# A change to a kernel

A Trainium2 kernel in Tile. Each change is traced through the code before it is run; then its result is given, and at the end why.

## The inputs

From the reference program:

~~~python
D_MODEL = 1024
BATCH = 1
SEQ = 512
DEPTH = 1
D_MIX = D_MODEL
D_CONV = D_MIX // 2
D_ATTN = D_MIX - D_CONV
HEAD_DIM = 64
N_HEADS = D_ATTN // HEAD_DIM
CONV_KERNEL = 31
DILATED_BRANCHES = ((128, 1), (512, 4), (2048, 16))
ROPE_THETA = 10000.0
N_EXPERTS = 32
TOP_K = 4
D_FF = D_MODEL
SWIGLU_LIMIT = 7.0
SWIGLU_ALPHA = 1.702
EXPERT_BLOCK = 128
LN_EPS = 1e-5
DEEPNORM_ALPHA = float((2 * DEPTH) ** 0.25)
DEEPNORM_BETA = float((8 * DEPTH) ** -0.25)
D_IN_PROJ = 2 * D_CONV + 3 * D_ATTN
kernel_name = "hymba_conformer_dilated_moe_deepnorm"
_drawn_inputs = setup_inputs
def setup_inputs(seed: int = 0) -> dict:
    key = jax.random.key(seed)
    ks = jax.random.split(key, 24)
    def nrm(k, shape, scale):
        return jax.random.normal(k, shape, jnp.float32) * scale
    L = DEPTH
    w_in = nrm(ks[2], (L, D_MODEL, D_IN_PROJ), D_MODEL ** -0.5)
    v_scale = jnp.concatenate([jnp.ones((D_IN_PROJ - D_ATTN,), jnp.float32),
                               jnp.full((D_ATTN,), DEEPNORM_BETA, jnp.float32)])
    w_in = w_in * v_scale
    positions = jnp.broadcast_to(jnp.arange(SEQ, dtype=jnp.int32), (BATCH, SEQ))
    return {
        "x": nrm(ks[0], (BATCH, SEQ, D_MODEL), 1.0),
        "positions": positions,
        "w_in": w_in,
        "conv_w": nrm(ks[3], (L, CONV_KERNEL, D_CONV), CONV_KERNEL ** -0.5),
        "conv_b": nrm(ks[4], (L, D_CONV), 0.02),
        "conv_ln_g": 1.0 + nrm(ks[5], (L, D_CONV), 0.02),
        "conv_ln_b": nrm(ks[6], (L, D_CONV), 0.02),
        "conv_pw_w": nrm(ks[7], (L, D_CONV, D_CONV), D_CONV ** -0.5 * DEEPNORM_BETA),
        "conv_pw_b": nrm(ks[8], (L, D_CONV), 0.02),
        "w_out": nrm(ks[9], (L, D_MIX, D_MODEL), D_MIX ** -0.5 * DEEPNORM_BETA),
        "ln1_g": 1.0 + nrm(ks[10], (L, D_MODEL), 0.02),
        "ln1_b": nrm(ks[11], (L, D_MODEL), 0.02),
        "router_w": nrm(ks[12], (L, D_MODEL, N_EXPERTS), D_MODEL ** -0.5),
        "router_b": nrm(ks[13], (L, N_EXPERTS), 0.01),
        "exp_w_gate": nrm(ks[14], (L, N_EXPERTS, D_MODEL, D_FF), D_MODEL ** -0.5),
        "exp_b_gate": nrm(ks[15], (L, N_EXPERTS, D_FF), 0.02),
        "exp_w_up": nrm(ks[16], (L, N_EXPERTS, D_MODEL, D_FF), D_MODEL ** -0.5),
        "exp_b_up": nrm(ks[17], (L, N_EXPERTS, D_FF), 0.02),
        "exp_w_down": nrm(ks[18], (L, N_EXPERTS, D_FF, D_MODEL), D_FF ** -0.5 * DEEPNORM_BETA),
        "exp_b_down": nrm(ks[19], (L, N_EXPERTS, D_MODEL), 0.02),
        "ln2_g": 1.0 + nrm(ks[20], (L, D_MODEL), 0.02),
        "ln2_b": nrm(ks[21], (L, D_MODEL), 0.02),
    }
def setup_inputs(seed=0):
    import zlib
    import numpy as np
    out = dict(_drawn_inputs(seed))
    spreads = {}
    factors = {'conv_b': 6.098,
     'conv_ln_g': 4.778,
     'conv_ln_b': 8.0,
     'conv_pw_b': 4.698,
     'router_b': 2.929,
     'exp_b_gate': 8.0,
     'exp_b_up': 8.0,
     'exp_b_down': 6.497,
     'ln2_g': 2.95,
     'ln2_b': 2.748}
    for name, (base, spread) in spreads.items():
        noise = np.random.default_rng([zlib.crc32(name.encode()), seed]).standard_normal(out[name].shape)
        drawn = base * np.exp(spread * noise) if base else spread * noise
        out[name] = __import__('jax').numpy.asarray(drawn.astype(out[name].dtype))
    for name, factor in factors.items():
        out[name] = (out[name] * factor).astype(out[name].dtype)
    return out
~~~

## The kernel

This version passes the check below. Parts that the changes do not touch are left out, as marked.

~~~python
import math
from contextlib import ExitStack
import concourse.bass as bass
import concourse.tile as tile
from concourse import mybir
from concourse.bass import ds
from concourse._compat import with_exitstack
F32 = mybir.dt.float32
F32R = mybir.dt.float32r
BF = mybir.dt.bfloat16
I32 = mybir.dt.int32
U32 = mybir.dt.uint32
AF = mybir.ActivationFunctionType
OP = mybir.AluOpType
AX = mybir.AxisListType
T, D, H, E, NE, TOPK = 512, 1024, 8, 64, 32, 4
TT, KT = T // 128, D // 128
DC = 512
KW = 31
EPS = 1e-5
ALPHA = float(2.0 ** 0.25)
# ... lines 22 to 24 left out
def plan():
    by = {n: [p for p in range(1, NE) if NBLK[p] == n] for n in (4, 3, 2, 1)}
    units = {4: [[p] for p in by[4]], 6: [by[3][i:i + 2] for i in range(0, len(by[3]), 2)], 2: [[p] for p in by[2]]}
    seq, work = [0], 4
    while any(units.values()):
        mean = sum(NBLK) / NE
        pick = min((n for n in units if units[n]),
                   key=lambda n: abs(work + n - mean * (len(seq) + len(units[n][0]))))
        seq += units[pick].pop(0)
        work += pick
    seq += by[1]
    rows, n = [], 0
    for p in seq:
# ... lines 38 to 44 stand in the diff
    c = np.zeros((128, CN), np.float32)
    p = np.arange(128)
# ... lines 47 to 54 stand in the diff
    c[:, C_QOFF] = p // 32 - 4
    c[:, C_P1] = p + 1
    c[:, C_EID] = p % 32
    c[:, C_KEYC] = 31 - p % 32 + BIG * (p % 32 == 0)
    c[:, C_KEYR:C_KEYR + 32] = 31 - np.arange(32) + BIG * (np.arange(32) == 0)
    c[:, C_HI:C_HI + 4] = 128 * np.arange(4)
    c[:, C_CAP:C_CAP + 32] = 32 * np.array(NBLK)
    return c
@with_exitstack
def tile_layer(ctx: ExitStack, tc: tile.TileContext, x, positions, w_in, conv_w, conv_b, conv_ln_g,
               conv_ln_b, conv_pw_w, conv_pw_b, w_out, ln1_g, ln1_b, router_w, router_b, exp_w_gate,
               exp_b_gate, exp_w_up, exp_b_up, exp_w_down, exp_b_down, ln2_g, ln2_b, cst_d, out,
               stop=None, dbg=None):
# ... lines 68 to 74 stand in the diff
    ctx.enter_context(tc.manual_schedule())
    stream, got = [], {}
    def win(name, c0):
        def f():
            t = wpool.tile([128, KT, 512], F32, name="wt")
            SP.dma_start(t, w_in[0, :, c0:c0 + 512].rearrange("(k p) f -> p k f", p=128))
            got[name] = t
        return f
    def wpw():
        t = wpool.tile([128, 4, 512], F32, name="wt")
        SP.dma_start(t, conv_pw_w[0].rearrange("(k p) f -> p k f", p=128))
        got["pw"] = t
    def wout(i):
        def f():
            t = wpool.tile([128, 4, 1024], F32, name="wt")
# ... lines 90 to 96 stand in the diff
    size = {"a": NW, "b": NWB}
    def advance(ring=None):
        if ring:
            freed[ring] += 1
        while nxt[0] < len(stream):
            r, f = stream[nxt[0]]
            if made[r] - freed[r] >= size[r]:
                break
            f()
            made[r] += 1
            nxt[0] += 1
    cst = per.tile([128, CN], F32, name="cst")
    S.dma_start(cst, cst_d)
    acc = per.tile([128, TT, D], F32, name="acc")
    for tt in range(TT):
        SP.dma_start(acc[:, tt], x[0, tt * 128:(tt + 1) * 128, :])
    advance()
# ... lines 114 to 125 stand in the diff
    fw = fr.enter_context(tc.tile_pool(name="fwork", bufs=2))
    pg = fr.enter_context(tc.tile_pool(name="pg", bufs=3, space=PSUM))
# ... lines 128 to 152 stand in the diff
    for cpart in (6.28125, 0.0019350051879882812, 3.0199159819540e-07):
# ... lines 154 to 333 stand in the diff
            V.tensor_tensor(cv[:, c], cv[:, c], rs, OP.mult)
            S.activation(u[:, c, 0:T], cv[:, c], AF.Silu, bias=cT[:, c, KW + 2:KW + 3], scale=cT[:, c, KW + 1:KW + 2])
            yield
        for o in range(4):
            ps = pg.tile([128, T], F32, name="pgt")
            for k in range(4):
# ... lines 340 to 347 stand in the diff
        st = fw.tile([128, 16], F32, name="lst")
# ... lines 349 to 356 stand in the diff
            V.scalar_tensor_tensor(z[:, c], acc[:, tt, c], ALPHA, ps, op0=OP.mult, op1=OP.add)
            V.bn_stats(st[:, hf * 6:hf * 6 + 6], z[:, c])
        V.bn_aggr(st[:, 12:14], st[:, 0:12])
        S.activation(st[:, 14:15], st[:, 13:14], AF.Sqrt, bias=epsc)
        V.reciprocal(st[:, 14:15], st[:, 14:15])
        V.scalar_tensor_tensor(z, z, st[:, 12:13], g1, op0=OP.subtract, op1=OP.mult)
        zv = z.rearrange("p (b q c) -> p q b c", b=8, q=4)
        bv = b1.rearrange("p (b q c) -> p q b c", b=8, q=4)
        for q in range(4):
            V.scalar_tensor_tensor(acc[:, tt, q * 256:(q + 1) * 256].rearrange("p (b c) -> p b c", b=8),
# ... lines 367 to 397 stand in the diff
                m = hf * 4 + j
                P.transpose(pt[:, j], acc[:, tt, m * 128:(m + 1) * 128], ident)
            if hf:
                S.activation(rT[:, 4:8], pt, AF.Copy)
            else:
                V.tensor_copy(rT[:, 0:4], pt)
        ps = pS.tile([128, 512], F32, name="ps")
        for m in range(8):
            P.matmul(ps[:, 0:NE], rT[:, m], rw[:, m], start=(m == 0), stop=(m == 7))
        L = fw.tile([128, NE], F32, name="L")
        V.tensor_tensor(L, ps[:, 0:NE], rb, OP.add)
        v8 = fw.tile([128, 8], F32, name="v8")
        V.max(v8, L)
        i8 = fw.tile([128, 8], U32, name="i8")
        V.max_index(i8, v8, L)
        sm = fw.tile([128, 16], F32, name="sm")
        V.tensor_scalar(sm[:, 0:1], v8[:, 0:1], -1.0, None, op0=OP.mult)
        S.activation(sm[:, 4:8], v8[:, 0:4], AF.Exp, bias=sm[:, 0:1], accum_out=sm[:, 1:2])
        V.tensor_copy(sm[:, 8:12], i8[:, 0:4])
# ... lines 417 to 437 stand in the diff
    for tt in range(TT):
        for _ in outp(tt):
            pass
        if tt:
            router(tt - 1)
    advance("a")
    advance("a")
    if stop == "front":
        SP.dma_start(dbg["x1"].rearrange("(t p) d -> p t d", p=128), acc)
        fr.close()
        return
    router(TT - 1)
    pc = pg.tile([128, 64], F32, name="pgt")
    for tt in range(TT):
        P.matmul(pc[:, 0:NE], onesb, MG[:, tt, 0], start=(tt == 0), stop=(tt == TT - 1))
    for tt in range(TT):
        P.matmul(pc[:, NE:NE + 1], mrep[:, tt].rearrange("p a e -> p (a e)"), onesb[:, 0:1], start=(tt == 0),
                 stop=(tt == TT - 1))
    key = fp.tile([128, 3 * NE], F32, name="key")
    V.scalar_tensor_tensor(key[:, 0:NE], pc[:, 0:NE], 32.0, cst[:, C_KEYR:C_KEYR + NE], op0=OP.mult, op1=OP.add)
    V.scalar_tensor_tensor(key[:, 64:65], pc[:, NE:NE + 1], 32.0, cst[:, C_KEYC:C_KEYC + 1], op0=OP.mult, op1=OP.add)
    V.tensor_scalar(key[:, NE:2 * NE], key[:, 0:NE], key[:, 64:65], 0.0, op0=OP.is_gt, op1=OP.add,
# ... lines 460 to 466 stand in the diff
    eidb = fp.tile([128, 1], BF, name="eidb")
    V.tensor_copy(eidb, cst[:, C_EID:C_EID + 1])
    pe = pS.tile([128, 512], F32, name="ps")
    P.matmul(pe[0:1, 0:NE], eidb[0:NE], perm[0:NE], start=True, stop=True)
    eidf = per.tile([1, NE], F32, name="eidf")
    V.tensor_copy(eidf, pe[0:1, 0:NE])
    eidi = per.tile([1, NE], I32, name="eidi")
    V.tensor_copy(eidi, eidf)
    pp = pg.tile([128, TT, 4, NE], F32, name="pgt")
# ... lines 476 to 482 stand in the diff
    for tt in range(TT):
        P.matmul(pr[:, tt], tri, mp[:, tt], start=True, stop=(tt == 0))
# ... lines 485 to 525 stand in the diff
    mw = mo.enter_context(tc.tile_pool(name="mw", bufs=2))
    gd = mo.enter_context(tc.tile_pool(name="gd", bufs=4, space=PSUM))
    cb = mo.enter_context(tc.tile_pool(name="cb", bufs=3, space=PSUM))
    sl = mo.enter_context(tc.tile_pool(name="sl", bufs=1, space=PSUM))
    iota1 = cst[:, C_IOTA1:C_IOTA1 + T]
    i1b = mw.tile([128, 128], BF, name="i1b", bufs=1)
    V.tensor_copy(i1b, cst[:, C_IOTA1:C_IOTA1 + 128])
    def expert_loads(tag, e):
        def gu_piece(c):
            def f():
                ei = e()
                t = wpool.tile([128, 2, 2, D], F32, name="wt")
                for gu, src in enumerate((exp_w_gate, exp_w_up)):
                    SP.dma_start(t[:, :, gu], src[0, ei, c * 256:(c + 1) * 256, :].rearrange(
                        "e (k p) f -> p (e k) f", p=128))
                got[tag, "gu", c] = t
            return f
        def dn_piece(c):
            def f():
                ei = e()
                t = wpb.tile([128, 4, D], F32, name="wb")
                SP.dma_start(t, exp_w_down[0, ei, c * 512:(c + 1) * 512, :].rearrange(
                    "e (k p) f -> p (e k) f", p=128))
                got[tag, "dn", c] = t
            return f
        return [("a", gu_piece(c)) for c in range(4)] + [("b", dn_piece(c)) for c in range(2)]
    def slots(g, members, rank, auxp):
        oh = mw.tile([128, TT, 128], BF, name="oh")
# ... lines 554 to 560 left out
        ps = sl.tile([128, 32], F32, name="sl")
        for tt in range(TT):
            P.matmul(ps[:, 0:2], oh[:, tt], auxp(members[0][0], tt)[:, 0:2], start=(tt == 0), stop=(tt == TT - 1))
        for p, r0, nr, b0 in members:
            for r in range(r0, r0 + nr):
                for tt in range(TT):
                    for q in range(4):
                        P.matmul(ps[q * 32:(q + 1) * 32, 4 + 5 * r:9 + 5 * r], oh[:, tt, r * 32:(r + 1) * 32], auxp(p, tt),
                                 start=(tt == 0), stop=(tt == TT - 1))
        ss = mw.tile([128, 32], F32, name="ss")
# ... lines 571 to 573 left out
        tk = mw.tile([128, 16], F32, name="tk", bufs=4)
        V.tensor_tensor(tk[:, 0:1], ss[:, 0:1], ss[:, 1:2], OP.add)
        V.tensor_tensor(tk[:, 4:4 + used], sv[:, :, 0], sv[:, :, 1], OP.add)
# ... lines 577 to 585 left out
    def xpose(st):
        st["xT"] = mw.tile([128, 4, 8, 32], F32, name="xTg")
        n = st["used"]
        V.transpose(st["xT"][:, 0:n].rearrange("p r b t -> p (r b t)"), st["xg"][:, 0:n].rearrange("p r c -> p (r c)"))
    def swiglu(st, r, ps):
# ... lines 591 to 594 left out
        sg = mw.tile([128, 256], F32, name="sg")
        V.tensor_scalar(gm, ps[:, 0], LIMIT, None, op0=OP.min)
        S.activation(sg, gm, AF.Sigmoid, scale=SALPHA)
        V.tensor_scalar(um, ps[:, 1], LIMIT, -LIMIT, op0=OP.min, op1=OP.max)
        V.scalar_tensor_tensor(um, um, 1.0, gm, op0=OP.add, op1=OP.mult)
        V.scalar_tensor_tensor(um, um, st["tk"][:, 8 + r:9 + r], sg, op0=OP.mult, op1=OP.mult)
        V.transpose(st["hT"][:, r].rearrange("p b t -> p (b t)"), um)
    def expert(tag, rows, sel, fill):
        ps = [gd.tile([128, 2, 256], F32, name="gd") for _ in rows]
# ... lines 604 to 618 left out
        units, i = [], 0
# ... lines 620 to 641 left out
        for u_, (st, r, n) in enumerate(units):
# ... lines 643 to 648 left out
            else:
                for q in range(4):
                    S.activation(y[r * 32:r * 32 + 32, q * 256:(q + 1) * 256], d[q * 32:q * 32 + 32, 0:256], AF.Copy)
    def combine(st):
        y, n = st["y"], st["used"]
        cg = mw.tile([128, T], F32R, name="cg", bufs=1)
        V.tensor_scalar(cg, iota1, st["tk"][:, 0:1], None, op0=OP.is_equal)
        if n < 4:
            V.memset(y[n * 32:128], 0.0)
        yh = mw.tile([128, D], F32R, name="yh", bufs=1)
        yl = mw.tile([128, D], F32R, name="yl", bufs=1)
        V.tensor_copy(yh, y)
        V.tensor_tensor(yl, y, yh.bitcast(F32), OP.subtract)
        for tt in range(TT):
            for hf in range(2):
                c = slice(hf * 512, (hf + 1) * 512)
                ps = cb.tile([128, 512], F32, name="cb")
                P.matmul(ps, cg[:, tt * 128:(tt + 1) * 128], yh[:, c], start=True, stop=False)
                P.matmul(ps, cg[:, tt * 128:(tt + 1) * 128], yl[:, c], start=False, stop=True)
                V.tensor_tensor(acc[:, tt, c], acc[:, tt, c], ps, OP.add)
            yield
    order, ngrp = plan()
    members = [[] for _ in range(ngrp)]
    for p, rows in order:
        for b, (g, r) in enumerate(rows):
# ... lines 674 to 676 left out
            else:
                members[g].append((p, r, 1, b))
    def place_expert(p):
        reg = []
        def f():
            if not reg:
                reg.append(SP.value_load(eidi[0:1, p:p + 1], min_val=0, max_val=NE - 1) if p else 0)
            return ds(reg[0], 1)
        return f
    for p, rows in order:
        stream += expert_loads(p, place_expert(p))
    advance()
    GS, combs = {}, []
    def need(g):
        if g < ngrp and g not in GS:
            GS[g] = slots(g, members[g], lambda p, tt: rk1[:, tt, p:p + 1], lambda p, tt: aux[:, tt, p])
    def fill():
        while combs:
            if next(combs[0], 0) is None:
                return
            combs.pop(0)
    def last_group(i):
# ... lines 699 to 704 stand in the diff
        for g in range(last_group(i + 1) + 1):
            need(g)
        expert(p, [(GS[g], r) for g, r in rows], selr[:, p], fill)
        for g in range(last_group(i + 1) + 1):
            if "xT" not in GS[g]:
                xpose(GS[g])
        while done < ngrp and (i + 1 == NE or order[i + 1][1][0][0] > done):
            combs.append(combine(GS[done]))
            done += 1
    n_it = nc.values_load(nit[0:1, 0:1], min_val=0, max_val=64)
    while combs:
        fill()
    ctr = mw.tile([128, 1], F32, name="ctr", bufs=1)
    V.memset(ctr, 0.0)
    with tc.For_i(0, n_it, 1):
        se = mw.tile([128, 4, NE], F32, name="se", bufs=1)
        V.tensor_scalar(se[:, 0], ov[:, 1], ctr, None, op0=OP.is_le)
        V.scalar_tensor_tensor(se[:, 0], ov[:, 2], ctr, se[:, 0], op0=OP.is_gt, op1=OP.mult)
        V.tensor_scalar(se[:, 1], ov[:, 1], ctr, -128.0, op0=OP.subtract, op1=OP.mult)
        V.tensor_tensor(se[:, 1], se[:, 1], cap, OP.add)
        V.tensor_tensor(se[:, 1], se[:, 1], se[:, 0], OP.mult)
        lr = mw.tile([128, 16], F32, name="lr", bufs=1)
        V.tensor_reduce(lr[:, 0:1], se[:, 1], axis=AX.X, op=OP.add)
        t3 = mw.tile([128, 5, NE], F32, name="t3", bufs=1)
        ax = mw.tile([128, TT, 5], BF, name="ax", bufs=1)
        axf = mw.tile([128, TT, 5], F32, name="axf", bufs=1)
        for tt in range(TT):
            V.tensor_tensor(t3[:, 0], rk1[:, tt], se[:, 0], OP.mult)
            V.tensor_reduce(lr[:, 4 + tt:5 + tt], t3[:, 0], axis=AX.X, op=OP.add)
        V.tensor_scalar(lr[:, 4:8], lr[:, 4:8], lr[:, 0:1], None, op0=OP.subtract)
        for tt in range(TT):
            V.tensor_tensor(t3, aux[:, tt].rearrange("p e j -> p j e"), se[:, 0:1].to_broadcast([128, 5, NE]), OP.mult)
            V.tensor_reduce(axf[:, tt], t3, axis=AX.X, op=OP.add)
        V.tensor_copy(ax, axf)
        V.tensor_tensor(se[:, 2], perm, se[:, 0], OP.mult)
        V.tensor_reduce(lr[:, 1:2], se[:, 2], axis=AX.X, op=OP.add)
        sel = mw.tile([128, 32], BF, name="sel", bufs=1)
        V.tensor_copy(sel, lr[:, 1:2].to_broadcast([128, 32]))
        V.tensor_tensor(se[0:1, 3], eidf, se[0:1, 0], OP.mult)
        V.tensor_reduce(lr[0:1, 2:3], se[0:1, 3], axis=AX.X, op=OP.add)
        ei = mw.tile([1, 1], I32, name="ei", bufs=1)
        V.tensor_copy(ei, lr[0:1, 2:3])
        V.tensor_scalar(ctr, ctr, 1.0, None, op0=OP.add)
        reg = SP.value_load(ei[0:1, 0:1], min_val=0, max_val=NE - 1)
        st = slots(0, [(0, 0, 4, 0)], lambda p, tt: lr[:, 4 + tt:5 + tt], lambda p, tt: ax[:, tt])
# ... lines 750 to 752 left out
        stream[:] = expert_loads("loop", lambda: ds(reg, 1))
# ... lines 754 to 756 left out
        for _ in combine(st):
# ... lines 758 to 766 left out
    for tt in range(TT):
        st = mw.tile([128, 16], F32, name="lst")
        for hf in range(2):
# ... lines 770 to 784 left out
def kernel(**inputs):
# ... lines 786 to 790 left out
    def give(name, a):
        arrays[f"in_{name}_dram"] = a
        args.append(nc.dram_tensor(f"in_{name}_dram", a.shape, mybir.dt.from_np(a.dtype), kind="ExternalInput").ap())
# ... lines 794 to 796 left out
    args.append(nc.dram_tensor("out_0_dram", (1, T, D), F32, kind="ExternalOutput").ap())
# ... lines 798 to 801 left out
~~~

## The check

Each version is built for the chip and then run in the instruction-level simulator with its race detector on. The run must end, and the outputs must be finite and agree with the reference within bounds. A version can fail by a data race, a semaphore race, a deadlock, NaN or inf, wrong values, a read of memory that it has not written, or a refusal by the build. The simulator fills memory that was never written with NaN and refuses most reads of bytes that still belong to an earlier tile. Tile gives a tile its slot at its first write; tiles of one tag take their slots in the order in which the code first writes them, while other ready work may be reordered; a deadlock over slots is found when the kernel is built. The race detector takes semaphore waits and drains, with what follows from them, as order. Queue order serves between TensorE's matmuls and transposes, except in the row-tile case below; on another engine it does not order a compute instruction's write after an earlier compute instruction's read, whatever the distance. It also counts as data races, when nothing orders them, two engines on one PSUM bank and 32-partition quadrant, reads included; two matmuls from different row tiles of one tiling mode into one bank and quadrant; and two Pool instructions in which different Q7 cores both read or both write the same 16 partitions, the cores being counted from each operand's start partition. A wait on an engine's compute instruction covers its earlier compute instructions. Most reads of SBUF or PSUM bytes last written under another tensor's name are refused, padding included.

## Change 1, to the kernel above

~~~diff
--- before.py
+++ after.py
@@ -38,7 +38,7 @@
         rows.append((p, [((n + b) // 4, (n + b) % 4) for b in range(NBLK[p])]))
         n += NBLK[p]
     return rows, -(-n // 4)
-C_ID, C_MASK, C_INVF, C_TRI, C_IOTA1, C_IOTA32 = 0, 128, 640, 672, 800, 1312
+C_ID, C_MASK, C_INVF, C_SGN, C_TRI, C_IOTA1, C_IOTA32 = 0, 128, 640, 641, 672, 800, 1312
 C_QOFF, C_P1, C_EID, C_KEYC, C_KEYR, C_HI, C_CAP, CN = 1344, 1345, 1346, 1347, 1348, 1380, 1384, 1416
 def shape_constants():
     import numpy as np
@@ -47,8 +47,9 @@
     c[:, C_ID:C_ID + 128] = np.eye(128)
     dlt = p[:, None] + 384 - np.arange(512)[None, :]
     mult = ((dlt <= 128) * 1 + (dlt % 4 == 0) * 1 + (dlt % 16 == 0) * 1) * (dlt >= 0)
-    c[:, C_MASK:C_MASK + 512] = np.where(mult > 0, np.log(np.maximum(mult, 1)), -1e30)
-    c[:, C_INVF:C_INVF + 32] = 10000.0 ** (-np.arange(0, 64, 2, dtype=np.float64) / 64)
+    c[:, C_MASK:C_MASK + 512] = 8.0 * np.where(mult > 0, np.log(np.maximum(mult, 1)), -1e29)
+    c[:, C_INVF] = 10000.0 ** (-2.0 * (p % 32) / 64)
+    c[:, C_SGN] = np.where(p % 64 < 32, -1.0, 1.0)
     c[:, C_TRI:C_TRI + 128] = p[:, None] < p[None, :]
     c[:, C_IOTA1:C_IOTA1 + 512] = np.arange(1, 513)
     c[:, C_IOTA32:C_IOTA32 + 32] = np.arange(32)
@@ -68,7 +69,7 @@
     nc = tc.nc
     V, S, P, G, SP = nc.vector, nc.scalar, nc.tensor, nc.gpsimd, nc.sync
     PSUM = bass.MemoryType.PSUM
-    NW, NWB = 5, 2
+    NW, NWB = 4, 3
     per = ctx.enter_context(tc.tile_pool(name="per", bufs=1))
     wpool = ctx.enter_context(tc.tile_pool(name="wts", bufs=NW))
     dram = ctx.enter_context(tc.tile_pool(name="scr", bufs=1, space=bass.MemoryType.DRAM))
@@ -90,7 +91,7 @@
             SP.dma_start(t, w_out[0, i * 512:(i + 1) * 512, :].rearrange("(k p) f -> p k f", p=128))
             got["wo", i] = t
         return f
-    stream += [("a", f) for f in (win("gt", 512), win("a", 0), win("q", 1024), win("k", 1536),
+    stream += [("a", f) for f in (win("gt", 512), win("a", 0), win("k", 1536), win("q", 1024),
                                   win("v", 2048), wpw, wout(0), wout(1))]
     nxt = [0]
     made, freed = {"a": 0, "b": 0}, {"a": 0, "b": 0}
@@ -114,12 +115,6 @@
     def bc(ap, n):
         return bass.AP(tensor=ap.tensor, offset=ap.offset, ap=[[0, 128], [1, n]])
     ident = cst[:, C_ID:C_ID + 128]
-    identb = per.tile([128, 128], BF, name="identb")
-    V.tensor_copy(identb, ident)
-    tri = per.tile([128, 128], BF, name="tri")
-    V.tensor_copy(tri, cst[:, C_TRI:C_TRI + 128])
-    onesb = per.tile([128, 128], BF, name="onesb")
-    V.memset(onesb, 1.0)
     x1d = dram.tile([T * 4, 256], F32, name="x1d")
     fr = ExitStack()
     fp = fr.enter_context(tc.tile_pool(name="front", bufs=1))
@@ -128,25 +123,54 @@
     pS = fr.enter_context(tc.tile_pool(name="pS", bufs=2, space=PSUM))
     pT = fr.enter_context(tc.tile_pool(name="pT", bufs=2, space=PSUM))
     pO = fr.enter_context(tc.tile_pool(name="pO", bufs=1, space=PSUM))
-    cw = fp.tile([36, DC], F32, name="cw")
+    cw = fw.tile([36, DC], F32, name="sg")
     S.dma_start(cw[0:KW], conv_w[0])
     for i, v in enumerate((conv_b, conv_ln_g, conv_ln_b, conv_pw_b)):
         S.dma_start(cw[KW + i:KW + i + 1], v)
-    posi = fp.tile([128, TT], I32, name="posi")
-    S.dma_start(posi, positions[0].rearrange("(t p) -> p t", p=128))
+    posi = fw.tile([128, T], I32, name="psb")
+    S.dma_start(posi, bc(positions, T))
     rw = fp.tile([128, 8, NE], F32, name="rw")
     rsrc = router_w[0].rearrange("(h l q c) e -> l q c h e", h=2, l=4, q=4, c=32)
-    for l in range(4):
-        for q in range(4):
-            S.dma_start(rw[l * 32:(l + 1) * 32, 2 * q:2 * q + 2, :], rsrc[l, q])
     rb = fp.tile([128, NE], F32, name="rb")
-    S.dma_start(rb, bc(router_b, NE))
-    posf = fp.tile([128, TT], F32, name="posf")
-    V.tensor_copy(posf, posi)
-    rt = fw.tile([128, 4, TT, 32], F32, name="t1", bufs=1)
-    ang, kk, sn, cs = (rt[:, i] for i in range(4))
-    V.tensor_tensor(ang, cst[:, None, C_INVF:C_INVF + 32].to_broadcast([128, TT, 32]),
-                    posf[:, :, None].to_broadcast([128, TT, 32]), OP.mult)
+    xh = fw.tile([128, KT, T], F32R, name="xh", bufs=1)
+    xl = fw.tile([128, KT, T], F32R, name="xl", bufs=1)
+    def split(hi, lo, src):
+        S.activation(hi, src, AF.Copy)
+        V.tensor_tensor(lo, src, hi.bitcast(F32), OP.subtract)
+    for tt in range(TT):
+        for hf in range(2):
+            ps = pg.tile([128, 4, 128], F32, name="pgt")
+            for j in range(4):
+                k = hf * 4 + j
+                P.transpose(ps[:, j], acc[:, tt, k * 128:(k + 1) * 128], ident)
+            ix = (slice(None), slice(hf * 4, hf * 4 + 4), slice(tt * 128, (tt + 1) * 128))
+            split(xh[ix], xl[ix], ps)
+    units = [(n, c) for c in range(4) for n in ("gt", "a")] + [(n, c) for c in range(4) for n in ("k", "q", "v")]
+    WS = {}
+    def split_w(i):
+        if i < len(units):
+            n, c = units[i]
+            wh = fw.tile([128, KT, 128], F32R, name="wh")
+            wl = fw.tile([128, KT, 128], F32R, name="wl")
+            split(wh, wl, got[n][:, :, c * 128:(c + 1) * 128])
+            WS[i] = (wh, wl)
+            if c == 3:
+                advance("a")
+    def unit_mm(i):
+        wh, wl = WS.pop(i)
+        ps = pg.tile([128, T], F32, name="pgt")
+        for pas, (w, xx) in enumerate(((wh, xh), (wh, xl), (wl, xh))):
+            for k in range(KT):
+                P.matmul(ps, w[:, k], xx[:, k], start=(pas == 0 and k == 0), stop=(pas == 2 and k == KT - 1))
+            if pas < 2:
+                yield None
+        yield ps
+    split_w(0)
+    split_w(1)
+    ang = fp.tile([128, T], F32, name="cosT")
+    kk = fp.tile([128, T], F32, name="sinT")
+    V.tensor_copy(kk, posi)
+    V.tensor_scalar(ang, kk, cst[:, C_INVF:C_INVF + 1], None, op0=OP.mult)
     MAGIC = 12582912.0
     V.tensor_scalar(kk, ang, 1.0 / (2 * math.pi), MAGIC, op0=OP.mult, op1=OP.add)
     V.tensor_scalar(kk, kk, MAGIC, None, op0=OP.subtract)
@@ -154,180 +178,169 @@
         V.scalar_tensor_tensor(ang, kk, -cpart, ang, op0=OP.mult, op1=OP.add)
     PI_DN = 3.1415925
     V.tensor_scalar(ang, ang, PI_DN, -PI_DN, op0=OP.min, op1=OP.max)
-    V.scalar_tensor_tensor(kk, ang, -1.0, ang, op0=OP.mult, op1=OP.max)
-    hpi = fp.tile([128, 1], F32, name="hpi")
-    V.memset(hpi, math.pi / 2)
-    S.activation(sn, ang, AF.Sin)
-    S.activation(cs, kk, AF.Sin, bias=hpi, scale=-1.0)
-    rot = {}
-    for nm, sc in (("q", 0.125), ("k", 1.0)):
-        co = fp.tile([128, TT, E], F32, name="co" + nm)
-        si = fp.tile([128, TT, E], F32, name="si" + nm)
-        for hf in range(2):
-            V.tensor_scalar(co[:, :, hf * 32:(hf + 1) * 32], cs, sc, None, op0=OP.mult)
-            V.tensor_scalar(si[:, :, hf * 32:(hf + 1) * 32], sn, sc if hf else -sc, None, op0=OP.mult)
-        rot[nm] = (co, si)
+    hpi = fp.tile([128, 2], F32, name="hpi")
+    V.memset(hpi[:, 0:1], math.pi / 2)
+    V.memset(hpi[:, 1:2], EPS)
+    epsc = hpi[:, 1:2]
+    sinT, cosT = kk, ang
+    S.activation(sinT, ang, AF.Sin)
+    V.scalar_tensor_tensor(cosT, ang, -1.0, ang, op0=OP.mult, op1=OP.max)
+    S.activation(cosT, cosT, AF.Sin, bias=hpi[:, 0:1], scale=-1.0)
+    V.tensor_scalar(sinT, sinT, cst[:, C_SGN:C_SGN + 1], None, op0=OP.mult)
     cT = fp.tile([128, 4, 36], F32, name="cT")
     ps = pT.tile([128, 512], F32, name="pt")
     for c in range(4):
         P.transpose(ps[:, c * 36:c * 36 + 35], cw[0:35, c * 128:(c + 1) * 128], ident[0:35, 0:35])
-    S.activation(cT[:, :, 0:35], ps[:, 0:144].rearrange("p (c k) -> p c k", c=4)[:, :, 0:35], AF.Copy)
-    xT = fp.tile([128, KT, T], F32, name="xT")
-    for tt in range(TT):
-        for hf in range(2):
-            ps = pg.tile([128, 4, 128], F32, name="pgt")
-            for j in range(4):
-                k = hf * 4 + j
-                P.transpose(ps[:, j], acc[:, tt, k * 128:(k + 1) * 128], ident)
-            dst = xT[:, hf * 4:hf * 4 + 4, tt * 128:(tt + 1) * 128]
-            if hf:
-                S.activation(dst, ps, AF.Copy)
-            else:
-                V.tensor_copy(dst, ps)
+    V.tensor_copy(cT[:, :, 0:35], ps[:, 0:144].rearrange("p (c k) -> p c k", c=4)[:, :, 0:35])
     PADW = KW - 1
     u = fp.tile([128, 4, PADW + T], F32, name="u")
     V.memset(u[:, :, 0:PADW], 0.0)
     cv = fp.tile([128, 4, T], F32, name="cv")
     convq = []
-    def conv_op(c, j):
-        if j == 0:
-            V.tensor_scalar(cv[:, c], u[:, c, 0:T], cT[:, c, 0:1], cT[:, c, KW:KW + 1], op0=OP.mult,
-                            op1=OP.add)
+    def conv(n):
+        for c, j in convq[:n]:
+            if j == 0:
+                V.tensor_scalar(cv[:, c], u[:, c, 0:T], cT[:, c, 0:1], cT[:, c, KW:KW + 1], op0=OP.mult, op1=OP.add)
+            else:
+                V.scalar_tensor_tensor(cv[:, c], u[:, c, j:j + T], cT[:, c, j:j + 1], cv[:, c], op0=OP.mult, op1=OP.add)
+        del convq[:n]
+    identb = per.tile([128, 128], BF, name="identb")
+    tri = per.tile([128, 128], BF, name="tri")
+    onesb = per.tile([128, 128], BF, name="onesb")
+    ones_c = fp.tile([128, 128], F32, name="ones_c")
+    kz = [fp.tile([128, 2, T], F32, name=f"kz{i}") for i in range(2)]
+    for z in kz:
+        G.memset(z[64:128, 0], 0.0)
+        G.memset(z[0:64, 1], 0.0)
+    G.memset(onesb, 1.0)
+    G.memset(ones_c, 1.0 / DC)
+    vt = fp.tile([128, TT, DC], F32, name="vt")
+    attT = fp.tile([128, 4, T], F32, name="attT")
+    PR, QK = {}, {}
+    def post(i, ps):
+        n, c = units[i]
+        if n == "gt":
+            PR["sg"] = fw.tile([128, T], F32, name="sg")
+            S.activation(PR["sg"], ps, AF.Sigmoid)
+        elif n == "a":
+            V.tensor_tensor(u[:, c, PADW:PADW + T], ps, PR["sg"], OP.mult)
+            convq.extend((c, j) for j in range(KW))
+        elif n == "v":
+            vT = fw.tile([128, T], F32, name="sg")
+            S.activation(vT, ps, AF.Copy)
+            QK["v", c] = vT
         else:
-            V.scalar_tensor_tensor(cv[:, c], u[:, c, j:j + T], cT[:, c, j:j + 1], cv[:, c], op0=OP.mult,
-                                   op1=OP.add)
-    def conv(n):
-        for _ in range(min(n, len(convq))):
-            conv_op(*convq.pop(0))
-    for c in range(4):
-        pgt = pg.tile([128, T], F32, name="pgt")
-        for k in range(KT):
-            P.matmul(pgt, got["gt"][:, k, c * 128:(c + 1) * 128], xT[:, k], start=(k == 0), stop=(k == KT - 1))
-        sg = fw.tile([128, T], F32, name="sg")
-        S.activation(sg, pgt, AF.Sigmoid)
-        pa = pg.tile([128, T], F32, name="pgt")
-        for k in range(KT):
-            P.matmul(pa, got["a"][:, k, c * 128:(c + 1) * 128], xT[:, k], start=(k == 0), stop=(k == KT - 1))
-        V.tensor_tensor(u[:, c, PADW:PADW + T], pa, sg, OP.mult)
-        convq += [(c, j) for j in range(KW)]
-        conv(22)
-    advance("a")
-    advance("a")
-    qT = fp.tile([128, 4, T], F32, name="qT")
-    kTt = fp.tile([128, 4, T], F32, name="kTt")
-    vt = fp.tile([128, TT, DC], F32, name="vt")
-    def proj(tt):
-        tok = slice(tt * 128, (tt + 1) * 128)
-        for nm, dst in (("q", qT), ("k", kTt), ("v", None)):
-            ps = pg.tile([128, 512], F32, name="pgt")
-            for k in range(KT):
-                P.matmul(ps, xT[:, k, tok], got[nm][:, k], start=(k == 0), stop=(k == KT - 1))
-                if k == KT // 2 - 1:
-                    yield
-            if nm == "v":
-                S.activation(vt[:, tt], ps, AF.Copy)
-                yield
-                return
-            co, si = rot[nm]
-            t1 = fw.tile([128, H, E], F32, name="t1", bufs=1)
-            t2 = fw.tile([128, H, E], F32, name="t2", bufs=1)
-            pv = ps.rearrange("p (h e) -> p h e", h=H)
-            V.tensor_tensor(t1, pv, co[:, tt:tt + 1, :].to_broadcast([128, H, E]), OP.mult)
-            V.tensor_tensor(t2[:, :, 0:32], pv[:, :, 32:64],
-                            si[:, tt:tt + 1, 0:32].to_broadcast([128, H, 32]), OP.mult)
-            V.tensor_tensor(t2[:, :, 32:64], pv[:, :, 0:32],
-                            si[:, tt:tt + 1, 32:64].to_broadcast([128, H, 32]), OP.mult)
-            V.tensor_tensor(t1, t1, t2, OP.add)
-            yield
-            pt = pT.tile([128, 4, 128], F32, name="pt")
-            for j in range(4):
-                P.transpose(pt[:, j], t1[:, 2 * j:2 * j + 2, :].rearrange("p h e -> p (h e)"), ident)
-            S.activation(dst[:, :, tok], pt, AF.Copy)
-            yield
-    def att(tt):
-        n = (tt + 1) * 128
-        tok = slice(tt * 128, n)
-        mask = cst[:, C_MASK + (3 - tt) * 128:C_MASK + 512]
-        po = pO.tile([128, 4, 128], F32, name="po")
+            sw = fw.tile([128, T], F32, name="sg")
+            for q in range(4):
+                S.activation(sw[q * 32:(q + 1) * 32], ps[(q ^ 1) * 32:(q ^ 1) * 32 + 32], AF.Copy)
+            t1 = fw.tile([128, T], F32, name="qr" if n == "q" else "psb")
+            V.tensor_tensor(t1, ps, cosT, OP.mult)
+            V.tensor_tensor(sw, sw, sinT, OP.mult)
+            if n == "q":
+                V.tensor_tensor(t1, t1, sw, OP.add)
+                QK["q", c] = t1
+            else:
+                for h in range(2):
+                    r = slice(h * 64, h * 64 + 64)
+                    V.tensor_tensor(kz[c % 2][r, h], t1[r], sw[r], OP.add)
+    def v_tok(c):
+        vT = QK.pop(("v", c))
+        pt = pT.tile([128, 4, 128], F32, name="pt")
+        for j in range(4):
+            P.transpose(pt[:, j], vT[:, j * 128:(j + 1) * 128], ident)
+        S.activation(vt[:, :, c * 128:(c + 1) * 128], pt, AF.Copy)
+    def att(c):
+        v_tok(c)
+        qr, kc = QK["q", c], kz[c % 2]
+        po = pO.tile([128, T], F32, name="po")
         PP = {}
-        def score(h):
-            r = slice((h % 2) * 64, (h % 2) * 64 + 64)
-            ps = pS.tile([128, 512], F32, name="ps")
-            P.matmul(ps[:, 0:n], qT[r, h // 2, tok], kTt[r, h // 2, 0:n], start=True, stop=True)
-            s = fw.tile([128, 512], F32, name="s")
-            st = fw.tile([128, 4], F32, name="st", bufs=4)
-            V.tensor_tensor_reduce(out=s[:, 0:n], in0=ps[:, 0:n], in1=mask, scale=1.0, scalar=-3e38,
-                                   op0=OP.add, op1=OP.max, accum_out=st[:, 0:1])
-            V.tensor_scalar(st[:, 1:2], st[:, 0:1], -1.0, None, op0=OP.mult)
-            S.activation(s[:, 0:n], s[:, 0:n], AF.Exp, bias=st[:, 1:2], accum_out=st[:, 2:3])
-            PP[h] = (s, st)
-        def trans(h):
-            s, st = PP[h]
-            V.reciprocal(st[:, 3:4], st[:, 2:3])
-            V.tensor_scalar(s[:, 0:n], s[:, 0:n], st[:, 3:4], None, op0=OP.mult)
-            pt = pT.tile([128, 4, 128], F32, name="pt")
+        def score(tt):
+            n = (tt + 1) * 128
+            mask = cst[:, C_MASK + (3 - tt) * 128:C_MASK + 512]
+            for h in range(2):
+                ps = pS.tile([128, T], F32, name="ps")
+                P.matmul(ps[:, 0:n], qr[:, tt * 128:n], kc[:, h, 0:n], start=True, stop=True)
+                s = fw.tile([128, T], F32, name="s", bufs=4)
+                st = fw.tile([128, 4], F32, name="st", bufs=8)
+                V.tensor_tensor_reduce(out=s[:, 0:n], in0=ps[:, 0:n], in1=mask, scale=0.125, scalar=-3e38, op0=OP.add,
+                                       op1=OP.max, accum_out=st[:, 0:1])
+                V.tensor_scalar(st[:, 1:2], st[:, 0:1], -1.0, None, op0=OP.mult)
+                S.activation(s[:, 0:n], s[:, 0:n], AF.Exp, bias=st[:, 1:2], accum_out=st[:, 2:3])
+                PP[tt, h] = (s, st)
+        def trans(tt):
+            n = (tt + 1) * 128
+            for h in range(2):
+                s, st = PP[tt, h]
+                V.reciprocal(st[:, 3:4], st[:, 2:3])
+                V.tensor_scalar(s[:, 0:n], s[:, 0:n], st[:, 3:4], None, op0=OP.mult)
+                pt = pT.tile([128, 4, 128], F32, name="pt")
+                for j in range(tt + 1):
+                    P.transpose(pt[:, j], s[:, j * 128:(j + 1) * 128], ident)
+                pb = fw.tile([128, 4, 128], F32, name="psb")
+                S.activation(pb[:, 0:tt + 1], pt[:, 0:tt + 1], AF.Copy)
+                PP[tt, h] = pb
+        def pv(tt):
+            pb = [PP.pop((tt, h)) for h in range(2)]
             for j in range(tt + 1):
-                P.transpose(pt[:, j], s[:, j * 128:(j + 1) * 128], ident)
-            pT_sb = fw.tile([128, 4, 128], F32, name="psb")
-            S.activation(pT_sb[:, 0:tt + 1], pt[:, 0:tt + 1], AF.Copy)
-            PP[h] = pT_sb
-        def pv(h):
-            pb = PP.pop(h)
-            r = slice((h % 2) * 64, (h % 2) * 64 + 64)
-            for j in range(tt + 1):
-                P.matmul(po[r, h // 2], vt[:, j, h * E:(h + 1) * E], pb[:, j], start=(j == 0), stop=(j == tt))
+                for h in range(2):
+                    P.matmul(po[h * 64:h * 64 + 64, tt * 128:(tt + 1) * 128],
+                             vt[:, j, c * 128 + h * 64:c * 128 + h * 64 + 64], pb[h][:, j], start=(j == 0), stop=(j == tt))
         score(0)
         yield
-        for h in range(H):
-            if h + 1 < H:
-                score(h + 1)
+        for tt in range(TT):
+            if tt + 1 < TT:
+                score(tt + 1)
             yield
-            trans(h)
+            trans(tt)
             yield
-            pv(h)
-        S.activation(attT[:, :, tok], po, AF.Copy)
+            pv(tt)
+        V.tensor_copy(attT[:, c], po)
         yield
-    def drive(main, fill, ratio=1.0, cv_n=0):
-        m, f = list_steps(main), list_steps(fill)
+    def chain(lo, hi, cvn):
+        for i in range(lo, hi):
+            split_w(i + 2)
+            for ps in unit_mm(i):
+                if ps is not None:
+                    post(i, ps)
+                conv(cvn)
+                yield
+    def drive(main, fill, ratio=1.0):
         credit = 0.0
-        for _ in m:
-            conv(cv_n)
+        fill = iter(fill)
+        for _ in main:
             credit += ratio
             while credit >= 1.0:
                 credit -= 1.0
-                next(f, None)
-        for _ in f:
-            conv(cv_n)
-    def list_steps(g):
-        return iter(g) if g is not None else iter(())
-    attT = fp.tile([128, 4, T], F32, name="attT")
-    drive(proj(0), None, cv_n=3)
-    drive(att(0), proj(1), ratio=0.6, cv_n=1)
-    drive(att(1), proj(2), ratio=0.6, cv_n=2)
-    drive(att(2), proj(3), ratio=0.6, cv_n=2)
-    conv(1000)
-    for _ in range(3):
-        advance("a")
-    ones_c = fp.tile([128, 128], F32, name="ones_c")
-    V.memset(ones_c, 1.0 / DC)
-    epsc = fp.tile([128, 1], F32, name="epsc")
-    V.memset(epsc, EPS)
+                next(fill, None)
+        for _ in fill:
+            pass
+    for _ in chain(0, 8, 4):
+        pass
+    V.tensor_copy(identb, ident)
+    V.tensor_copy(tri, cst[:, C_TRI:C_TRI + 128])
+    for l in range(4):
+        for q in range(4):
+            S.dma_start(rw[l * 32:(l + 1) * 32, 2 * q:2 * q + 2, :], rsrc[l, q])
+    S.dma_start(rb, bc(router_b, NE))
+    for _ in chain(8, 11, 3):
+        pass
+    for c in range(3):
+        drive(chain(11 + 3 * c, 14 + 3 * c, 2), att(c))
     def convtail():
+        conv(1000)
         pm = pg.tile([128, T], F32, name="pgt")
         for c in range(4):
             P.matmul(pm, ones_c, cv[:, c], start=(c == 0), stop=(c == 3))
         yield
-        sq = []
         for c in range(4):
             V.tensor_tensor(cv[:, c], cv[:, c], pm, OP.subtract)
             q2 = fw.tile([128, T], F32, name="sg")
             S.activation(q2, cv[:, c], AF.Square)
-            sq.append(q2)
             if c == 0:
                 pvv = pg.tile([128, T], F32, name="pgt")
             P.matmul(pvv, ones_c, q2, start=(c == 0), stop=(c == 3))
             yield
-        rs = fw.tile([128, T], F32, name="t1", bufs=1)
+        rs = fw.tile([128, T], F32, name="qr")
         S.activation(rs, pvv, AF.Sqrt, bias=epsc)
         V.reciprocal(rs, rs)
         for c in range(4):
@@ -340,8 +353,8 @@
                 P.matmul(ps, got["pw"][:, k, o * 128:(o + 1) * 128], u[:, k, 0:T], start=(k == 0), stop=(k == 3))
             S.activation(cv[:, o], ps, AF.Identity, bias=cT[:, o, KW + 3:KW + 4])
             yield
-        advance()
-    zs = xT.rearrange("p k t -> p (k t)").rearrange("p (a d) -> p a d", a=TT)
+        advance("a")
+    zs = None
     def outp(tt):
         tok = slice(tt * 128, (tt + 1) * 128)
         z = zs[:, tt]
@@ -349,8 +362,8 @@
         for hf in range(2):
             ps = pg.tile([128, 512], F32, name="pgt")
             for k in range(KT):
-                P.matmul(ps, (cv[:, k, tok] if k < 4 else attT[:, k - 4, tok]), got["wo", k // 4][:, k % 4, hf * 512:(hf + 1) * 512],
-                         start=(k == 0), stop=(k == KT - 1))
+                P.matmul(ps, (cv[:, k, tok] if k < 4 else attT[:, k - 4, tok]),
+                         got["wo", k // 4][:, k % 4, hf * 512:(hf + 1) * 512], start=(k == 0), stop=(k == KT - 1))
                 if k % 4 == 3:
                     yield
             c = slice(hf * 512, (hf + 1) * 512)
@@ -367,31 +380,22 @@
                                    zv[:, q], st[:, 14:15], bv[:, q], op0=OP.mult, op1=OP.add)
         SP.dma_start(x1d[tt * 512:(tt + 1) * 512, :].rearrange("(p q) c -> p (q c)", q=4), acc[:, tt])
         yield
-    def seq(*gs):
-        for g in gs:
-            yield from g
-    drive(att(3), convtail(), ratio=0.8)
-    kf = kTt.rearrange("p k t -> p (k t)")
-    g1, b1 = kf[:, 0:D], kf[:, D:2 * D]
+    drive(att(3), convtail(), ratio=1.3)
+    zs = fw.tile([128, TT, D], F32, name="xh", bufs=1)
+    bfs = fw.tile([128, 4, TT * 4 * NE], BF, name="xl", bufs=1)
+    g1, b1 = (z.rearrange("p k t -> p (k t)") for z in kz)
     S.dma_start(g1, bc(ln1_g, D))
     S.dma_start(b1, bc(ln1_b, D))
-    rTs = qT.rearrange("p k t -> p (k t)").rearrange("p (a m t) -> p a m t", a=2, m=8)
-    vf = vt.rearrange("p k t -> p (k t)")
-    bdn, t0 = vf[:, 0:D], vf[:, D:2 * D]
-    V.memset(bdn, 0.0)
-    S.dma_start(bdn[0:NE], exp_b_down[0])
     rk1 = per.tile([128, TT, NE], F32, name="rk1")
     aux = per.tile([128, TT, NE, 5], BF, name="aux")
     V.tensor_copy(aux[:, :, :, 0], cst[:, C_HI:C_HI + 4][:, :, None].to_broadcast([128, TT, NE]))
     V.tensor_copy(aux[:, :, :, 1], cst[:, C_P1:C_P1 + 1][:, :, None].to_broadcast([128, TT, NE]))
-    MG = fp.tile([128, TT, 4, NE], BF, name="MG")
-    mrep = fp.tile([128, TT, 4, NE], BF, name="mrep")
-    MGT = fp.tile([128, TT, 128], BF, name="MGT")
-    GT = u[:, 0, 0:T]
-    V.memset(GT, 0.0)
+    MG, mrep = (bfs[:, i].rearrange("p (t a e) -> p t a e", t=TT, a=4) for i in range(2))
+    MGT = bfs[:, 2].rearrange("p (t c) -> p t c", t=TT)
+    Gf = per.tile([128, TT, NE], F32, name="Gf")
     def router(tt):
         tok = slice(tt * 128, (tt + 1) * 128)
-        rT = rTs[:, tt % 2]
+        rT = fw.tile([128, 8, 128], F32, name="wh")
         for hf in range(2):
             pt = pT.tile([128, 4, 128], F32, name="pt")
             for j in range(4):
@@ -417,21 +421,18 @@
         ohk = fw.tile([128, 4, NE], F32, name="ohk")
         V.tensor_tensor(ohk, cst[:, None, C_IOTA32:C_IOTA32 + NE].to_broadcast([128, 4, NE]),
                         sm[:, 8:12][:, :, None].to_broadcast([128, 4, NE]), OP.is_equal)
-        msk = fw.tile([128, 3, NE], F32, name="msk")
+        msk = fw.tile([128, 2, NE], F32, name="msk")
         V.tensor_reduce(msk[:, 0], ohk.rearrange("p k e -> p e k"), axis=AX.X, op=OP.add)
         V.tensor_copy(MG[:, tt, 0], msk[:, 0])
         V.tensor_copy(mrep[:, tt], msk[:, 0:1].to_broadcast([128, 4, NE]))
         V.reciprocal(sm[:, 2:3], sm[:, 1:2])
         V.tensor_scalar(sm[:, 4:8], sm[:, 4:8], sm[:, 2:3], None, op0=OP.mult)
         V.tensor_tensor(ohk, ohk, sm[:, 4:8][:, :, None].to_broadcast([128, 4, NE]), OP.mult)
-        V.tensor_reduce(msk[:, 1], ohk.rearrange("p k e -> p e k"), axis=AX.X, op=OP.add)
-        V.tensor_copy(MG[:, tt, 1], msk[:, 1])
-        V.tensor_tensor(msk[:, 2], msk[:, 1], MG[:, tt, 1], OP.subtract)
-        V.tensor_copy(MG[:, tt, 2], msk[:, 2])
-        V.tensor_tensor(MG[:, tt, 3], msk[:, 2], MG[:, tt, 2], OP.subtract)
-        pt = pT.tile([128, 128], F32, name="pt")
-        P.transpose(pt[0:NE, 0:128], msk[:, 1], ident)
-        S.activation(GT[0:NE, tok], pt[0:NE], AF.Copy)
+        V.tensor_reduce(Gf[:, tt], ohk.rearrange("p k e -> p e k"), axis=AX.X, op=OP.add)
+        V.tensor_copy(MG[:, tt, 1], Gf[:, tt])
+        V.tensor_tensor(msk[:, 1], Gf[:, tt], MG[:, tt, 1], OP.subtract)
+        V.tensor_copy(MG[:, tt, 2], msk[:, 1])
+        V.tensor_tensor(MG[:, tt, 3], msk[:, 1], MG[:, tt, 2], OP.subtract)
         ptb = pT.tile([128, 128], BF, name="pt")
         P.transpose(ptb, MG[:, tt].rearrange("p a e -> p (a e)"), identb)
         V.tensor_copy(MGT[:, tt], ptb)
@@ -460,7 +461,7 @@
                     accum_out=key[:, 65:66])
     perm = per.tile([128, NE], BF, name="perm")
     V.tensor_scalar(perm, cst[:, C_IOTA32:C_IOTA32 + NE], key[:, 65:66], None, op0=OP.is_equal)
-    bd = fp.tile([128, 4, NE], BF, name="bd")
+    bd = bfs[:, 3, 0:128].rearrange("p (a e) -> p a e", a=4)
     V.memset(bd, 0.0)
     for j in range(4):
         V.tensor_copy(bd[j * 32:(j + 1) * 32, j], perm[j * 32:(j + 1) * 32])
@@ -476,7 +477,7 @@
     for tt in range(TT):
         P.matmul(pp[:, tt].rearrange("p a e -> p (a e)"), MGT[:, tt], bd.rearrange("p a e -> p (a e)"), start=True,
                  stop=True)
-    mp = fp.tile([128, TT, NE], BF, name="mp")
+    mp = per.tile([128, TT, NE], BF, name="mp")
     V.tensor_copy(mp, pp[:, :, 0])
     V.tensor_copy(aux[:, :, :, 2:5].rearrange("p t e j -> p t j e"), pp[:, :, 1:4])
     pr = pg.tile([128, TT, NE], F32, name="pgt")
@@ -485,41 +486,6 @@
         for i in range(tt):
             P.matmul(pr[:, tt], onesb, mp[:, i], start=False, stop=(i == tt - 1))
     V.scalar_tensor_tensor(rk1, pr, 1.0, mp, op0=OP.add, op1=OP.mult)
-    selr = per.tile([128, NE, 32], BF, name="selr")
-    V.tensor_copy(selr, perm[:, :, None].to_broadcast([128, NE, 32]))
-    ov = per.tile([128, 4, NE], F32, name="ov")
-    pcs = pS.tile([128, 512], F32, name="ps")
-    for tt in range(TT):
-        P.matmul(pcs[:, 0:NE], onesb, mp[:, tt], start=(tt == 0), stop=(tt == TT - 1))
-    cap = cst[:, C_CAP:C_CAP + NE]
-    V.tensor_tensor(ov[:, 0], pcs[:, 0:NE], cap, OP.subtract)
-    V.tensor_scalar(ov[:, 1], ov[:, 0], 0.0, None, op0=OP.is_gt)
-    for r in range(1, 4):
-        V.scalar_tensor_tensor(ov[:, 1], ov[:, 0], 128.0 * r, ov[:, 1], op0=OP.is_gt, op1=OP.add)
-    V.tensor_copy(ov[:, 2], ov[:, 1])
-    for sft in (1, 2, 4, 8, 16):
-        V.tensor_copy(ov[:, 3], ov[:, 2])
-        V.tensor_tensor(ov[:, 2, sft:NE], ov[:, 3, sft:NE], ov[:, 3, 0:NE - sft], OP.add)
-    V.tensor_tensor(ov[:, 1], ov[:, 2], ov[:, 1], OP.subtract)
-    nit = per.tile([1, 1], I32, name="nit")
-    V.tensor_copy(nit, ov[0:1, 2, NE - 1:NE])
-    bdp = bdn.rearrange("p (b q c) -> p q b c", b=8, q=4)
-    for tt in range(TT):
-        for hf in range(2):
-            ps = pg.tile([128, 512], F32, name="pgt")
-            P.matmul(ps, GT[:, tt * 128:(tt + 1) * 128], bdp[:, 2 * hf:2 * hf + 2], start=True, stop=True)
-            c = slice(hf * 512, (hf + 1) * 512)
-            V.scalar_tensor_tensor(acc[:, tt, c], acc[:, tt, c], ALPHA, ps, op0=OP.mult, op1=OP.add)
-    bT = per.tile([96, 2, D], BF, name="bT")
-    for gu, src in enumerate((exp_b_gate, exp_b_up)):
-        for j in range(3):
-            S.dma_start(t0[j * 32:(j + 1) * 32], src[0])
-        V.tensor_copy(bT[:, gu], t0[0:96])
-        V.tensor_tensor(t0[0:96], t0[0:96], bT[:, gu], OP.subtract)
-        for j in (1, 2):
-            V.tensor_copy(bT[j * 32:(j + 1) * 32, gu], t0[j * 32:(j + 1) * 32])
-        V.tensor_tensor(t0[64:96], t0[64:96], bT[64:96, gu], OP.subtract)
-        V.tensor_copy(bT[64:96, gu], t0[64:96])
     fr.close()
     mo = ExitStack()
     wpb = mo.enter_context(tc.tile_pool(name="wtsb", bufs=NWB))
@@ -699,6 +665,52 @@
         return order[min(i, NE - 1)][1][-1][0]
     for g in range(last_group(0) + 1):
         need(g)
+    selr = mw.tile([128, NE, 32], BF, name="selr", bufs=1)
+    V.tensor_copy(selr, perm[:, :, None].to_broadcast([128, NE, 32]))
+    bT = mw.tile([96, 2, D], BF, name="bT", bufs=1)
+    for gu, src in enumerate((exp_b_gate, exp_b_up)):
+        t0 = mw.tile([128, D], F32, name="yh", bufs=1)
+        for j in range(3):
+            S.dma_start(t0[j * 32:(j + 1) * 32], src[0])
+        V.tensor_copy(bT[:, gu], t0[0:96])
+        V.tensor_tensor(t0[0:96], t0[0:96], bT[:, gu], OP.subtract)
+        for j in (1, 2):
+            V.tensor_copy(bT[j * 32:(j + 1) * 32, gu], t0[j * 32:(j + 1) * 32])
+        V.tensor_tensor(t0[64:96], t0[64:96], bT[64:96, gu], OP.subtract)
+        V.tensor_copy(bT[64:96, gu], t0[64:96])
+    bdn = mw.tile([128, D], F32, name="yl", bufs=1)
+    V.memset(bdn, 0.0)
+    S.dma_start(bdn[0:NE], exp_b_down[0])
+    GT = mw.tile([128, T], F32, name="cg", bufs=1)
+    V.memset(GT, 0.0)
+    ps = cb.tile([128, 512], F32, name="cb")
+    for tt in range(TT):
+        P.transpose(ps[0:NE, tt * 128:(tt + 1) * 128], Gf[:, tt], ident)
+    V.tensor_copy(GT[0:NE], ps[0:NE])
+    bdp = bdn.rearrange("p (b q c) -> p q b c", b=8, q=4)
+    for tt in range(TT):
+        for hf in range(2):
+            ps = cb.tile([128, 512], F32, name="cb")
+            P.matmul(ps, GT[:, tt * 128:(tt + 1) * 128], bdp[:, 2 * hf:2 * hf + 2], start=True, stop=True)
+            c = slice(hf * 512, (hf + 1) * 512)
+            V.scalar_tensor_tensor(acc[:, tt, c], acc[:, tt, c], ALPHA, ps, op0=OP.mult, op1=OP.add)
+    ov = mw.tile([128, 4, NE], F32, name="ov", bufs=1)
+    pcs = cb.tile([128, 512], F32, name="cb")
+    for tt in range(TT):
+        P.matmul(pcs[:, 0:NE], onesb, mp[:, tt], start=(tt == 0), stop=(tt == TT - 1))
+    cap = cst[:, C_CAP:C_CAP + NE]
+    V.tensor_tensor(ov[:, 0], pcs[:, 0:NE], cap, OP.subtract)
+    V.tensor_scalar(ov[:, 1], ov[:, 0], 0.0, None, op0=OP.is_gt)
+    for r in range(1, 4):
+        V.scalar_tensor_tensor(ov[:, 1], ov[:, 0], 128.0 * r, ov[:, 1], op0=OP.is_gt, op1=OP.add)
+    V.tensor_copy(ov[:, 2], ov[:, 1])
+    for sft in (1, 2, 4, 8, 16):
+        V.tensor_copy(ov[:, 3], ov[:, 2])
+        V.tensor_tensor(ov[:, 2, sft:NE], ov[:, 3, sft:NE], ov[:, 3, 0:NE - sft], OP.add)
+    V.tensor_tensor(ov[:, 1], ov[:, 2], ov[:, 1], OP.subtract)
+    nit = mw.tile([1, 1], I32, name="nit", bufs=1)
+    V.tensor_copy(nit, ov[0:1, 2, NE - 1:NE])
+    for g in range(last_group(0) + 1):
         xpose(GS[g])
     done = 0
     for i, (p, rows) in enumerate(order):
~~~

### Trace

**Step 1, the hunks in order.**
- Constants: `C_SGN` is column 641, inside the old `C_INVF` range. The mask is pre-multiplied by 8.
- `NW, NWB = 4, 3`, in `wts` and `wtsb`.
- The stream order becomes gt, a, k, q, v, pw, wo0, wo1.
- `identb`, `tri` and `onesb` move later. `cw` takes tag `sg`, and `posi` takes tag `psb`.
- `xh` and `xl` (F32R, bufs=1) replace `xT`. New `wh` and `wl` (bufs=2, the default of `fwork`) are filled by `split_w` and read by `unit_mm`.
- RoPE tables are transposed (`sinT`, `cosT`). The k halves are zero-padded in `kz[0..1]`, with `G.memset` calls.
- `post`, `v_tok` and `chain` are new; `att(c)` and `drive` are rewritten.
- `zs` and `bfs` reuse tags `xh` and `xl`. `g1` and `b1` live in `kz`. `Gf` and `mp` move to `per`.
- `selr`, `bT`, `GT`, `bdn` and `ov` move to the `mw` pool after the front closes.

**Step 2, constants.** `C_INVF` at column 640 and `C_SGN` at 641 stay below `C_TRI` = 672. The score uses scale=0.125 on a mask holding 8·log(mult), so log(mult) survives if the scale covers the sum. If it covered only `in0`, the values would be wrong. Old code used scale 1.0 and gives no evidence either way. The choice of -1e29·8 is consistent with scaling the sum. The printed lines do not settle this further.

**Step 3, the weight ring.** The first `advance()` makes gt, a, k, q, so made=4 and freed=0. `split_w(6)` is gt with c=3; it frees one and makes v. `split_w(7)` frees a and makes pw. The first use of v is unit 10, split at i=8, after v was made. `split_w(17)` makes wo0 and `split_w(18)` makes wo1. `split_w(19)` frees v, then come pw in `convtail` and two more frees: 8 frees for 8 tiles. Each DMA is written after the reads of the slot it takes. The ring is sound.

**Step 4, space in the front, in bytes.**
- per: cst 5664, acc 16384, three BF squares 768, rk1 512, aux 1280, Gf 512, perm 64, eidf and eidi 256, mp 256: 25696.
- wts: 65536.
- front: rw 1024, rb 128, cosT and sinT 4096, hpi 32, cT 576, u 8672, cv 8192, ones_c 512, kz 8192, vt 8192, attT 8192, key 384, eidb 32: 48224.
- fwork: sg 4096, psb 4096, xh and xl 32768, wh and wl 16384, qr 4096, s 8192, small tiles about 2432: 72064.

The total is 211520 against about 208 KiB. It fits by about 1,300 bytes, unless left-out tiles add more.

**Step 5, tags `sg`, `psb`, `qr`, `s`.** `s` has 4 buffers for two tt steps of two heads. `qr` holds q(c) while q(c+1) is written. A k unit's `psb` is consumed in `post`, before `trans` takes two more, and `pv` reads those before the next k unit. `vT` waits for `v_tok` with no more than one other `sg` tile. In each, the last reader of the old tile stands before the new first write in the code.

**Step 6, tags `wh` and `wl`.** Before the chain, `split_w(0)` and `split_w(1)` fill both slots. Trip i=0 opens with `split_w(i + 2)`, the third tile, while `WS[0]` is read only later by `unit_mm(0)`. Does this lock up? The `wh(2)` write on ScalarE needs `wh(0)` free, and the `wl(2)` write on VectorE needs `wl(0)` free. The readers are the TensorE passes of unit 0, whose operands were all produced earlier. If the builder lets TensorE run on past the blocked writes, trips 0 to 10 resolve, because no TensorE instruction in them stands behind a later V or S result of the same trip.

**Step 7, the same tags under `drive(chain(11, 14), att(0))`.** Trip i=11 in queue order:
- V and S: `split_w(13)`. `wl(13)` needs the slot of `wl(11)`, whose last read is pass 2 of unit 11, `(wl, xh)`.
- TensorE: pass 0 of unit 11, then a yield.
- Fill step 0: `v_tok(0)`, then `score(0)`, with two `ps` tiles in `pS` (bufs=2). Their readers are two `V.tensor_tensor_reduce` instructions, behind the `wl(13)` subtract on VectorE.
- TensorE: pass 1 of unit 11, then a yield.
- Fill step 1: `score(1)` writes a third `ps`. It needs the first one's slot, so the first reduce on VectorE must finish.
- TensorE: pass 2 of unit 11, behind `score(1)`.

The cycle is: `score(1)` waits for the VectorE reduce; the reduce stands behind the `wl(13)` subtract; the subtract waits for pass 2 of unit 11; pass 2 stands behind `score(1)`. Under `tc.manual_schedule()` with each engine kept in code order, nothing breaks it. If the builder requires a release to be written before the write that needs it, the lock comes sooner, at `split_w(2)`. Only moving pass 2 ahead of `score(1)` would avoid it.

**Step 8, the middle trip.** At i=12, `wl(14)` needs pass 2 of unit 12. Fill steps 3 and 4, `pv(0)` with `score(2)` and then `trans(1)`, sit between its passes. Their `ps` slots and their `s` tiles need VectorE and ScalarE work behind the same subtract. The pattern repeats up to i=17; from i=18 `split_w` does nothing.

**Step 9, the Pool memsets.** `G.memset(z[64:128, 0], 0.0)` starts at partition 64, so cores 0 to 3 write 64–127. `G.memset(onesb, 1.0)` starts at 0, so cores 4 to 7 write 64–127. The tiles differ, so no tile dependency makes a wait, and the Trainium skill's GPSIMD engine reference says consecutive Pool instructions are no barrier between the Q7 cores. By the check's rule this is a data race, unless the builder orders them. It can appear only once the program is built and simulated.

**Step 10, PSUM and operands.** `po` groups of the two heads lie on partitions 0–63 and 64–127, in different quadrants. Groups of different tt use disjoint columns and close before the next opens, so the bits cleared by a later start do no harm. That agrees with the Trainium skill's PSUM page. In each `tensor_tensor` that reads `ps`, the other input is in SBUF. `GT` rows 32–127 and `bdn` are zeroed before the full-height matmul.

**Step 11, weighing.** Two faults stand: the slot cycle of `wl` with `pS`, met while the kernel is built, and, unless the builder orders them, the race of the Pool memsets, met only in the simulator. The cycle rests on code order being kept per engine, which the manual schedule suggests but no printed line proves. If the builder reorders around it, the Pool race remains, unless the builder orders those memsets too. The forecast is a deadlock over slots.

Verdict before the run: it deadlocks (chance of passing: 17 in 100).

### Result

The version deadlocked.

~~~text
DeadlockException: Deadlock detected!
Tile wt_1057 (needed by I-1058, InstDMACopy from kernel.py::91) is waiting for a slot of tag 'wt' (without tag= or offset=, a tile's tag is its name) of pool 'wts' (bufs=4); all of that tag's slots are held by wt_370, wt_415, wt_76, wt_78.
Tile ps_740 (needed by I-741, InstMatmult from kernel.py::262) is waiting for a slot of tag 'ps' (without tag= or offset=, a tile's tag is its name) of pool 'pS' (bufs=2); all of that tag's slots are held by ps_716, ps_723.
Tile wl_695 (needed by I-697, InstTensorTensor from kernel.py::139) is waiting for a slot of tag 'wl' (without tag= or offset=, a tile's tag is its name) of pool 'fwork' (bufs=2); all of that tag's slots are held by wl_608, wl_655.
If the tiles on a line above must be live at the same time, raise bufs= for their tag or give some of them another tag.
  line 810, in kernel: with tile.TileContext(nc) as tc:
~~~

## Trying a fix

Step 7 found it: wl_695 at line 139 is the blocked split, ps_740 at line 262 the score matmul behind it, and wt_1057 at line 91 only follows. `split_w(i + 2)` must follow pass 2 of unit i. Step 9's Pool race is mended too, should the builder not order those memsets, by VectorE memsets.

~~~diff
--- before.py
+++ after.py
@@ -211,6 +211,6 @@
     kz = [fp.tile([128, 2, T], F32, name=f"kz{i}") for i in range(2)]
     for z in kz:
-        G.memset(z[64:128, 0], 0.0)
-        G.memset(z[0:64, 1], 0.0)
+        V.memset(z[64:128, 0], 0.0)
+        V.memset(z[0:64, 1], 0.0)
     G.memset(onesb, 1.0)
     G.memset(ones_c, 1.0 / DC)
@@ -299,8 +299,8 @@
     def chain(lo, hi, cvn):
         for i in range(lo, hi):
-            split_w(i + 2)
             for ps in unit_mm(i):
                 if ps is not None:
                     post(i, ps)
+                    split_w(i + 2)
                 conv(cvn)
                 yield
~~~

Each `wh` and `wl` pair is now written after all three passes over the pair it replaces, and still one unit ahead of its use; the weight ring keeps its order. The Pool memsets left both start at partition 0. No tile is added. The remaining risks are the front's spare bytes, about 1,300, numerics of the new mask scale, and left-out lines of the expert part with `NW` at 4. Chance of passing: 77 in 100.

The patched version passed the check.

The run confirms the cause and both edits together; the patched version was not run on a chip. Moving `split_w` cures the cycle, and gives up issuing the split before the unit's own matmuls. The try's "`split_w(i + 2)` must follow pass 2 of unit i" is too strong: by the code, a third buffer for both `wh` and `wl` would also break the cycle, but its 8192 bytes do not fit in the roughly 1,300 that step 4 leaves. The memset hunk was not tested alone: the tries' "Step 9's Pool race is mended too" rests on a race that no run reported, and takes the zeroing of `kz` off Pool. No other printed place needs mending.

## Why change 1 failed

Under `tc.manual_schedule()` each engine keeps code order, so a write must not wait for a reader that is queued behind an instruction which itself needs a result queued behind that write. The rule is borne out by the message and the code. Before the change the projections read `got[nm]` directly and `proj` wrote its work tiles after its last matmul, so no slot-limited write was issued before the interleaved passes that free its slot.

On a chip. The build stops while the instructions are being ordered, so no program exists and nothing reaches a chip.

The trace in hindsight. The forecast before the run was right, and step 7 decided it.

Two statements are false. Step 8 says that the `ps` slots of its fill steps need work behind the same subtract; `score(2)` needs the reduces of `score(1)`, which are written in trip 11, ahead of the `wl(14)` subtract. What closes the lock in that trip is `trans(1)`, whose transposes read `s` after a `V.tensor_scalar` queued behind the subtract. Step 7 says "Only moving pass 2 ahead of `score(1)` would avoid it"; the patched version leaves both in place and moves `split_w`.

Step 11's "Two faults stand" is firmer than the evidence for the second. The failing build stopped before the simulator, and the patched version no longer has the Pool memsets of `kz`, so the printed runs leave the race of step 9 unproven.

The result settles that `split_w(2)` did not lock. The patched version settles the `scale=0.125` doubt of step 2 and the space of step 4, whose sum of 211520 bytes recounts correctly. Step 7 relied on an assumed code order, which the result bears out.

To carry over. When a generator issues a slot-limited write before the passes that free its slot, and another generator is interleaved between those passes, follow each engine's queue in code order and check that no step in between needs a result queued behind that write.
